# A change to a kernel

A Trainium2 kernel in raw Bass. Each change is traced through the code before it is run; then its result is given, and at the end why.

## The inputs

From the reference program:

~~~python
D_MODEL = 1024
BATCH = 1
SEQ = 256
DEPTH = 2
HEAD_DIM = 64
ROPE_THETA = 10000.0
EPS = 1e-6
SWA_WIDTH = D_MODEL // 2
SWA_Q_HEADS = SWA_WIDTH // HEAD_DIM
SWA_KV_HEADS = SWA_Q_HEADS // 4
SWA_GROUP = SWA_Q_HEADS // SWA_KV_HEADS
WINDOW = 128
BLOCK = 128
DIFF_V_DIM = 2 * HEAD_DIM
DIFF_WIDTH = D_MODEL - SWA_WIDTH
DIFF_HEADS = DIFF_WIDTH // DIFF_V_DIM
MIX_WIDTH = SWA_WIDTH + DIFF_WIDTH
COL_QA = SWA_Q_HEADS * HEAD_DIM
COL_KA = SWA_KV_HEADS * HEAD_DIM
COL_VA = SWA_KV_HEADS * HEAD_DIM
COL_QD = DIFF_HEADS * 2 * HEAD_DIM
COL_KD = DIFF_HEADS * 2 * HEAD_DIM
COL_VD = DIFF_HEADS * DIFF_V_DIM
IN_COLS = COL_QA + COL_KA + COL_VA + COL_QD + COL_KD + COL_VD
SPLITS = [COL_QA, COL_QA + COL_KA, COL_QA + COL_KA + COL_VA,
          COL_QA + COL_KA + COL_VA + COL_QD,
          COL_QA + COL_KA + COL_VA + COL_QD + COL_KD]
D_FF = 3584
N_EXPERTS = 8
TOP_K = 2
MOE_ROWS = 256
N_DENSE = (DEPTH + 1) // 2
N_MOE = DEPTH // 2
N_MOD = 6
def setup_inputs(seed: int = 0) -> dict:
    key = jax.random.key(seed)
    ks = jax.random.split(key, 24)
    f32 = jnp.float32
    nrm = lambda k, shape, s: jax.random.normal(k, shape, f32) * s
    D, F, E = D_MODEL, D_FF, N_EXPERTS
    return {
        "x": nrm(ks[0], (BATCH, SEQ, D), 1.0),
        "c": nrm(ks[1], (BATCH, D), 1.0),
        "positions": jnp.broadcast_to(jnp.arange(SEQ, dtype=jnp.int32)[None, :], (BATCH, SEQ)),
        "ada_w": nrm(ks[2], (DEPTH, D, N_MOD * D), D ** -0.5),
        "ada_b": nrm(ks[3], (DEPTH, N_MOD * D), 0.02),
        "norm_mix_g": 1.0 + nrm(ks[4], (DEPTH, D), 0.02),
        "norm_ffn_g": 1.0 + nrm(ks[5], (DEPTH, D), 0.02),
        "w_in": nrm(ks[6], (DEPTH, D, IN_COLS), D ** -0.5),
        "w_out": nrm(ks[7], (DEPTH, MIX_WIDTH, D), MIX_WIDTH ** -0.5),
        "sink": nrm(ks[8], (DEPTH, SWA_Q_HEADS), 0.5),
        "lam_q1": nrm(ks[9], (DEPTH, HEAD_DIM), 0.1),
        "lam_k1": nrm(ks[10], (DEPTH, HEAD_DIM), 0.1),
        "lam_q2": nrm(ks[11], (DEPTH, HEAD_DIM), 0.1),
        "lam_k2": nrm(ks[12], (DEPTH, HEAD_DIM), 0.1),
        "subln_g": 1.0 + nrm(ks[13], (DEPTH, DIFF_V_DIM), 0.02),
        "ffn_w_gate": nrm(ks[14], (N_DENSE, D, F), D ** -0.5),
        "ffn_w_up": nrm(ks[15], (N_DENSE, D, F), D ** -0.5),
        "ffn_w_down": nrm(ks[16], (N_DENSE, F, D), F ** -0.5),
        "router_w": nrm(ks[17], (N_MOE, D, E), D ** -0.5),
        "moe_w_gate": nrm(ks[18], (N_MOE, E, D, F), D ** -0.5),
        "moe_w_up": nrm(ks[19], (N_MOE, E, D, F), D ** -0.5),
        "moe_w_down": nrm(ks[20], (N_MOE, E, F, D), F ** -0.5),
        "final_g": 1.0 + nrm(ks[21], (D,), 0.02),
    }
def setup_inputs(seed=0):
    import zlib
    import numpy as np
    out = dict(_drawn_inputs(seed))
    spreads = {}
    factors = {'norm_mix_g': 2.72,
     'sink': 64.0,
     'lam_q1': 4.274,
     'lam_q2': 2.974,
     'subln_g': 3.343,
     'final_g': 7.581}
    for name, (base, spread) in spreads.items():
        noise = np.random.default_rng([zlib.crc32(name.encode()), seed]).standard_normal(out[name].shape)
        drawn = base * np.exp(spread * noise) if base else spread * noise
        out[name] = __import__('jax').numpy.asarray(drawn.astype(out[name].dtype))
    for name, factor in factors.items():
        out[name] = (out[name] * factor).astype(out[name].dtype)
    return out
~~~

## The kernel

This version passes the check below. Parts that the changes do not touch are left out, as marked.

~~~python
import collections
import math
from contextlib import ExitStack
import numpy as np
import concourse.bass as bass
from concourse import mybir
ALU = mybir.AluOpType
ACT = mybir.ActivationFunctionType
AX_X = mybir.AxisListType.X
F32 = mybir.dt.float32
F32R = mybir.dt.float32r
I32 = mybir.dt.int32
U32 = mybir.dt.uint32
P = 128
D = 1024
SEQ = 256
DEPTH = 2
NT = SEQ // P
KD = D // P
HEAD = 64
# ... lines 21 to 30 left out
N_EXP = 8
# ... lines 32 to 39 left out
IN_CHUNKS = 5
OUT_CHUNKS = 2
ADA_CHUNKS = 12
RING = 3
SPARE = (RING, RING + 1)
ADA_FIRST = 4
ADA_LATER = [[(layer, n) for n in range(ADA_FIRST, ADA_CHUNKS)] for layer in range(DEPTH)]
ADA_STEP = [0, 1, 2, 3, 4, 5, 6, 7]
ADA_DENSE = [(1, n) for n in range(ADA_FIRST)]
# ... lines 49 to 55 left out
IN_ORDER = [(0, 0), (1, 0), (0, 1), (1, 1)] + [(c, t) for c in range(2, IN_CHUNKS) for t in range(NT)]
IN_BANK = [0, 1, 2, 3, 4, 5, 6, 7, 0, 1]
OUT_ORDER = [(0, 0), (1, 0), (0, 1), (1, 1)]
OUT_BANK = {(0, 0): 2, (1, 0): 4, (0, 1): 3, (1, 1): 5}
# ... lines 60 to 66 left out
NPH = 4
WIDE = (1024, 1024, 1024, 512)
HU = 256
# ... lines 70 to 76 stand in the diff
SLOT_PASSES = ("A", "ABX", "X", "AX", "X", "AB", "A", "A")
GROUPS = ((0,), (1, 2), (3, 4), (5, 6), (7,))
OVER_PASSES = "AB"
# ... lines 80 to 88 left out
MOST = max(GROUP_CAP)
GROUP_AT = [0, max(GROUP_CAP[0::2])]
ROWS_WIDE = GROUP_AT[1] + max(GROUP_CAP[1::2])
UNIT_BANKS = {"A": (0, 1), "B": (2, 3), "X": (4,)}
# ... lines 93 to 110 left out
def chunk_order():
    order = []
    for s, n in STEPS:
        order += [("gu", s, n, i) for i in range(GU_CHUNKS[n])]
        for t, m in ended_by(s, n):
            order += [("down", t, m, i) for i in range(DOWN_CHUNKS[m])]
    return order
def plan_chunks():
    queue, loads, before, plan = list(FIRST_USE), [0] * RAWS, [None] * RAWS, {}
    for g, chunk in enumerate(chunk_order()):
# ... lines 121 to 126 left out
        before[b] = g
    return plan, before[ROWS_BUF]
CHUNK_PLAN, ROWS_FREE = plan_chunks()
N_CHUNKS = len(CHUNK_PLAN)
# ... lines 131 to 142 left out
Signals = collections.namedtuple(
    "Signals", "loaded used silu act turned copied pick gathered rows y stored")
class MainSlot:
    def __init__(self, s):
        j = GROUP_OF[s]
        self.s, self.passes, self.rows_at = s, SLOT_PASSES[s], GROUP_AT[j % 2] + SLOT_BASE[s] - GROUP_BASE[j]
        self.down_at, self.down_free, self.starts = DOWN_AT[s], DOWN_FREE[s], s not in SHARES_BANK
    def at(self, n):
        return STEPS.index((self.s, n)) + 1
    def buffer(self, *chunk):
        return CHUNK_PLAN[(chunk[0], self.s, *chunk[1:])][1]
    def loaded(self, *chunk):
        return 32 * CHUNK_PLAN[(chunk[0], self.s, *chunk[1:])][2]
    def used(self, *chunk):
        return CHUNK_PLAN[(chunk[0], self.s, *chunk[1:])][0] + 1
# ... lines 158 to 171 left out
def tiles_of(n):
    return (1, 0) if n == 2 * DEPTH else (0, 1)
# ... lines 174 to 180 left out
def plan_ring():
    loads, holder, plan = [0] * (RING + 2), [None] * (RING + 2), {}
    def put(name, slot, holds):
        plan[name] = (slot, holder[slot], loads[slot] + 16)
        loads[slot] += 16
        holder[slot] = holds
    def mixer(layer, at):
        for c in range(IN_CHUNKS) if layer else range(2, IN_CHUNKS):
            put(("in", layer, c), (at + c) % RING, ("split", IN_BASE[layer] + 2 * c + 2))
        last = (at + IN_CHUNKS) % RING
        put(("out", layer, 0), last, ("split", OUT_BASE[layer] + 2))
# ... lines 192 to 198 stand in the diff
        put(("ada", 0, n), n % 2, ("ada", n + 1))
    for c in range(2):
        put(("in", 0, c), 2, ("split", 2 * c + 2))
    mixer(0, ADA_FIRST)
# ... lines 203 to 206 left out
    for (of, n), slot in zip(ADA_DENSE, ADA_DENSE_SLOT):
        put(("ada", of, n), slot, ("ada", ADA_CHUNKS * of + n + 1))
# ... lines 209 to 211 left out
def build(nc, x_in, c_in, positions, inv_freq, ada_w, ada_b, mix_g, ffn_g, w_in, w_out, sink,
# ... lines 213 to 215 left out
    with ExitStack() as ctx:
# ... lines 217 to 221 left out
        def place(name, shape, dtype, at=None):
            words = int(np.prod(shape[1:]))
            size = words * 4
            return nc.alloc_sbuf_tensor_at(name, shape, dtype, offset=region(size) if at is None else at)
# ... lines 226 to 233 left out
        spare = {slot: raw[r] for slot, r in zip(SPARE, (3, 5))}
# ... lines 235 to 253 left out
        fing = place("fing", [P, D], F32)
# ... lines 255 to 262 left out
        lamv = place("lamv", [P, 4, DEPTH * HEAD], F32, at + 13312)
        subg = place("subg", [P, DEPTH, P], F32, at + 15360)
# ... lines 265 to 277 left out
        pick = place("pick", [P, NT, MOST], F32, at_pick)
# ... lines 279 to 281 left out
        ident = place("ident", [P, P], F32)
        iota_row = place("iota_row", [P, MOST], F32)
        ones = place("ones", [P, P], F32)
        before = place("before", [P, P], F32)
# ... lines 286 to 294 left out
        sinks = place("sinks", [P, DEPTH * N_WIN], F32)
        negsink = place("negsink", [P, DEPTH * N_WIN], F32)
        lams = place("lams", [P, 2, DEPTH], F32)
        lame = place("lame", [P, 2, DEPTH], F32)
        neglam = place("neglam", [P, DEPTH], F32)
        subgs = place("subgs", [P, DEPTH, P], F32)
# ... lines 301 to 306 stand in the diff
        modc = place("modc", [P, DEPTH, 6, KD], F32)
        A = place("A", [P, DEPTH, 2, KD], F32)
        half_neg = place("half_neg", [P, 8], F32)
# ... lines 310 to 377 left out
        y_rows = nc.dram_tensor("y_rows_of_slots", (OVER_BASE + MAX_OVER * OVER_CAP, D), F32, kind="Internal").ap()
        y_over = y_rows[OVER_BASE:].rearrange("(o p) n -> o p n", p=OVER_CAP)
        assert top[0] <= nc.sbuf_usable_end, top[0]
        ps = ctx.enter_context(nc.psum_tensor("ps", [P, 8, 512], F32))
# ... lines 382 to 392 left out
        ada_used, mod_ready, cols_ps, cols_ready = sem("ada_used"), sem("mod_ready"), sem("cols_ps"), sem("cols_ready")
        gate_mix, gate_ff = sem("gate_mix"), sem("gate_ff")
        sq_done, ms_done, rstd_done, xn_done = sem("sq_done"), sem("ms_done"), sem("rstd_done"), sem("xn_done")
# ... lines 396 to 405 left out
        router_ready, shift_ps, logit_ps = sem("router_ready"), sem("shift_ps"), sem("logit_ps")
        ffn_sq, xt_ps, xt_done = sem("ffn_sq"), sem("xt_ps"), sem("xt_done")
        first_gathered, first_rows = sem("first_gathered"), sem("first_rows")
# ... lines 409 to 417 left out
        main = signals("m_", m_loaded)
# ... lines 419 to 480 left out
        def held(slot):
            return W[:, slot, :] if slot < RING else spare[slot][:]
        def halves(hslot):
            return (Hg[:, hslot, :], Lg[:, hslot, :]) if hslot < 2 else (Hd[:], Ld[:])
        def straight_parts(kind, layer, c):
            base = IN_BASE[layer] + 2 * c + (IN_PARTS if kind == "out" else 0)
            n = PART if kind == "out" or c < IN_CHUNKS - 1 else PART // 2
            i = c + (IN_CHUNKS if kind == "out" else 0)
            hslot = 2 if (kind, c) == ("out", 1) else i % 2
            for h in range(2):
                if hslot == 2:
                    freed = 0
                elif i >= 2:
                    freed = base + h - 3
                elif layer:
# ... lines 496 to 498 left out
                yield base + h, plan[(kind, layer, c)][0], hslot, h * n, n, freed
# ... lines 500 to 507 left out
        def _(sp):
            def free(holder):
                if holder is None:
                    return
                what, value = holder
                if what == "ada":
                    sp.wait_ge(ada_used, value)
                elif what == "parts":
# ... lines 516 to 519 left out
            def load(name, dst, src):
                slot, holder, _ = plan[name]
                free(holder)
                sp.dma_start(dst, src).then_inc(w_loaded[slot], 16)
            def ada(chunks):
                for layer, n in chunks:
                    slot = plan[("ada", layer, n)][0]
                    load(("ada", layer, n), held(slot).rearrange("p (k n) -> p k n", k=2),
# ... lines 528 to 540 left out
            def columns_in(layer):
                for c in range(IN_CHUNKS) if layer else range(2, IN_CHUNKS):
                    n = 512 if c < IN_CHUNKS - 1 else 256
                    slot = plan[("in", layer, c)][0]
                    load(("in", layer, c), W[:, slot, 0:KD * n].rearrange("p (k n) -> p k n", k=KD),
                         in_v[layer, :, :, 512 * c:512 * c + n])
            def columns_out(layer, c):
                slot = plan[("out", layer, c)][0]
                load(("out", layer, c), W[:, slot, :].rearrange("p (k n) -> p k n", k=KD),
                     out_v[layer, :, :, 512 * c:512 * c + 512])
            def mixer(layer):
# ... lines 552 to 557 stand in the diff
                with sp.Fori(0, NB) as j:
                    for c in range(2):
                        value = j * PARTS + (FF_BASE[0] - PARTS + 2 * c + 2)
# ... lines 561 to 573 left out
            def load_chunk(z, sig, e, kind, n, i):
                b = z.buffer(kind, n, i)
                if kind == "gu":
                    per = CH // (2 * WIDE[n])
                    dst = gu_view(raw[b], n)
                    for g, view in enumerate((moe_gate_v, moe_up_v)):
                        src = view[bass.ds(e, 1), :, per * i:per * i + per, 1024 * n:1024 * n + WIDE[n]]
                        sp.dma_start(dst[:, :, g, :], src.rearrange("a p k n -> p (a k) n")).then_inc(
                            sig.loaded[b], 16)
                else:
                    dst = raw[b][:].rearrange("p (j n) -> p j n", n=D)
                    for h in range(2):
                        src = moe_down_v[bass.ds(e, 1), 2 * n + i, :, 2 * h:2 * h + 2, :]
# ... lines 587 to 603 stand in the diff
                    with sp.Fori(0, MAX_OVER) as o:
                        used = sp.value_load(table[0:1, 1, bass.ds(o, 1)], min_val=0, max_val=1)
                        with sp.If(used > 0):
                            e = sp.value_load(table[0:1, 0, bass.ds(o + N_EXP, 1)], min_val=0, max_val=N_EXP - 1)
                            z = OverSlot(o)
                            for p, (kind, n, i) in enumerate(OVER_ORDER):
                                if p < OVER_RING:
                                    sp.wait_ge(main.used, ROWS_FROM)
                                else:
                                    sp.wait_ge(over.used, z.used(*OVER_ORDER[p - OVER_RING]))
                                load_chunk(z, over, e, kind, n, i)
# ... lines 615 to 623 stand in the diff
                        sp.wait_ge(main.stored, STORED[LAST])
                        sp.dma_start(done_mark[0:1, :], inv_freq[0:1, 0:1]).then_inc(y_early, 16)
                    if s not in expert:
# ... lines 627 to 629 left out
                    g, b, _, prior = CHUNK_PLAN[(kind, s, n, i)]
                    if prior is None:
                        first_free(b)
                    else:
                        sp.wait_ge(main.used, prior + 1)
                    load_chunk(MainSlot(s), main, expert[s], kind, n, i)
# ... lines 636 to 646 left out
            sp.wait_ge(ada_used, ADA_CHUNKS)
# ... lines 648 to 651 left out
            for i in range(2 * NT):
                t, cols = tiles_of(2 * DEPTH)[i // 2], slice(512 * (i % 2), 512 * (i % 2) + 512)
# ... lines 654 to 657 left out
        def _(pool):
            pool.memset(ident[:], 0.0).then_inc(setup_done, 1)
            pool.memset(mask[:], 0.0).then_inc(setup_done, 1)
            pool.memset(ones[:], 1.0).then_inc(setup_done, 1)
            pool.memset(half_neg[:], -0.5).then_inc(setup_done, 1)
            pool.wait_ge(setup_done, 4)
            pool.affine_select(out=ident[:], in_=ident[:], compare_op=ALU.not_equal, fill=1.0, base=0,
                               pattern=[[-1, P]], channel_multiplier=1).then_inc(setup_done, 1)
            pool.affine_select(out=before[:], in_=ones[:], compare_op=ALU.is_gt, fill=0.0, base=0,
# ... lines 667 to 677 left out
            pool.affine_select(out=tri[:], in_=ones[:, 0:(N_EXP + 1) * N_EXP].rearrange("p (e n) -> p e n", n=N_EXP),
# ... lines 679 to 693 left out
            for layer in range(DEPTH):
# ... lines 695 to 709 left out
            pool.wait_ge(main.used, ROWS_FREE + 1)
# ... lines 711 to 719 left out
        def _(act):
# ... lines 721 to 814 left out
            def dense():
# ... lines 816 to 853 left out
                def last():
# ... lines 855 to 873 left out
            def silu(sig, z, n):
                a, b = wide_passes(z.passes), 2 if n < NPH - 1 else 1
                act.wait_ge(sig.used, z.used("gu", n, GU_CHUNKS[n] - 1))
# ... lines 877 to 881 left out
                i.then_inc(sig.silu, 1)
            def turned_units(sig, z, n):
                j = 4 if n < NPH - 1 else 2
                act.wait_ge(sig.turned, z.at(n))
# ... lines 886 to 892 left out
                i.then_inc(sig.copied, 1)
            def modulated_rows(sig, count, at, n, banks):
                act.wait_ge(sig.gathered, count)
# ... lines 896 to 898 left out
                a.then_inc(sig.rows, 1)
            def modulated_group(j, banks):
                modulated_rows(main, j, GROUP_AT[j % 2], GROUP_CAP[j], banks)
            def store_rows(sig, z, to):
                act.wait_ge(sig.y, z.s + 1)
                for c in z.passes:
                    r = pass_row(z.passes, c)
                    for h in range(STORES[c]):
                        n, w = PASS_ROWS[c], D // STORES[c]
                        src = ysbX[n * h:n * h + n, :] if c == "X" else ysb[n * h:n * h + n, z.down_at[c][0] - 5, :]
                        act.dma_start(to(r, n, slice(w * h, w * h + w)), src).then_inc(sig.stored, 16)
            def store_main(s):
                store_rows(main, MainSlot(s),
                           lambda r, n, cols: y_rows[SLOT_BASE[s] + r:SLOT_BASE[s] + r + n, cols])
            def step(s, n):
                z = MainSlot(s)
# ... lines 915 to 921 left out
                silu(main, z, n)
                turned_units(main, z, n)
# ... lines 924 to 939 left out
            def experts():
                act.wait_ge(gate_ff, 8 * 16 * DEPTH)
                for k in range(KD):
                    if k % 2 == 0:
                        act.wait_ge(first_gathered, k // 2 + 1)
# ... lines 945 to 976 left out
            act.dma_start(fing[:], final_g.partition_broadcast(P)).then_inc(late_loaded, 16)
# ... lines 978 to 980 left out
                act.dma_start(dst, src).then_inc(bias_loaded, 16)
            attention(0)
# ... lines 983 to 989 stand in the diff
            square(1, 0)
            high_part(FF_BASE[0], plan["dense"], 0, 2)
# ... lines 992 to 1022 left out
        def _(dve):
            step = Count(dve_step)
            def then(instruction):
                dve.wait_ge(dve_step, step.mark(instruction))
# ... lines 1027 to 1032 left out
            def straight(kind, layer, c):
                for q, wslot, hslot, off, n, _ in straight_parts(kind, layer, c):
                    low(q, wslot, hslot, off, n)
            def low_of(kind, layer, c, h):
                low(*list(straight_parts(kind, layer, c))[h][:-1])
# ... lines 1038 to 1058 left out
            def differences():
                dve.wait_ge(consts_loaded, CONSTS)
                for i in range(2):
                    then(dve.tensor_tensor(lamv[:, 2 * i, :], lamv[:, 2 * i, :], lamv[:, 2 * i + 1, :], ALU.mult))
                    last = dve.reduce_sum(lams[:, i, :], lamv[:, 2 * i, :].rearrange("p (l n) -> p l n", l=DEPTH), AX_X)
                last.then_inc(lam_dot, 1)
                dve.wait_ge(lam_exp, 1)
                then(dve.tensor_tensor(neglam[:], lame[:, 1, :], lame[:, 0, :], ALU.subtract))
                for layer in range(DEPTH):
# ... lines 1068 to 1078 left out
            def mod_round(layer, r):
                dve.wait_ge(ada_used, ADA_CHUNKS * layer + 4 * r + 4)
                dve.wait_ge(bias_loaded, 192 if layer else 64)
                bank = 7 if (layer, r) == (1, 0) else 2
                dve.tensor_tensor(modrow[:, r, :], ps[:, bank, :], modrow[:, r, :], ALU.add).then_inc(mod_ready, 1)
            def lead_round(n):
                rows, block, cols = lead_block(n)
                s, a = LEAD[n]
                dve.wait_ge(ada_used, n + 1)
# ... lines 1088 to 1139 left out
            def normal(n, i):
                t = tiles_of(n)[i]
                dve.wait_ge(rstd_done, NT * n + i + 1)
                if n < 4:
                    dve.tensor_scalar(xn[:, t, :], x[:, t, :], rstd[:, t:t + 1], None, ALU.mult).then_inc(xn_done, 1)
                else:
                    for h in range(2):
                        cols = slice(512 * h, 512 * h + 512)
                        dve.scalar_tensor_tensor(out=xn[:, t, cols], in0=x[:, t, cols], scalar=rstd[:, t:t + 1],
                                                 in1=fing[:, cols], op0=ALU.mult, op1=ALU.mult).then_inc(out_ready, 1)
# ... lines 1150 to 1165 left out
            def rope(layer, c, t):
# ... lines 1167 to 1176 left out
                bank = ps[:, IN_BANK[j], :]
                last = None
                for col, heads, tile in ROPE_GROUPS[c]:
# ... lines 1180 to 1191 left out
                    last = dve.tensor_tensor(qk[:, t, tile * P:tile * P + heads * HEAD],
                                             rope_a[:, 0:heads * HEAD], rope_b[:, 0:heads * HEAD], ALU.add)
                    if tile == 4:
                        for h in range(2):
                            at = (tile + 1) * P + (1 - h) * HEAD
                            last = dve.tensor_tensor(qk[:, t, at:at + HEAD], rope_a[:, h * HEAD:h * HEAD + HEAD],
                                                     rope_b[:, h * HEAD:h * HEAD + HEAD], ALU.add)
                for col, n, to in V_GROUPS[c]:
                    last = dve.tensor_copy(v[:, t, to:to + n], bank[:, col:col + n])
                last.then_inc(rope_done, 1)
# ... lines 1202 to 1294 left out
            def dense():
# ... lines 1296 to 1333 left out
                def last():
# ... lines 1335 to 1364 left out
            def picks_of(j):
                then(dve.tensor_scalar(rel[:], dest_f[:], -float(GROUP_BASE[j]), None, ALU.add))
                if j == 1:
                    dve.wait_ge(first_gathered, KD // 2)
                else:
                    dve.wait_ge(main.gathered, j - 1)
                picks(rel, GROUP_CAP[j], then).then_inc(main.pick, 1)
            def gated(sig, z, n):
                a, b = wide_passes(z.passes), 2 if n < NPH - 1 else 1
                dve.wait_ge(sig.silu, z.at(n))
# ... lines 1375 to 1380 left out
                i.then_inc(sig.act, 1)
            def output_rows(sig, z):
                a = wide_passes(z.passes)
                dve.wait_ge(sig.used, z.used("down", NPH - 1, 0))
                if "X" in z.passes:
                    bank, col = z.down_at["X"]
                    i = dve.tensor_tensor(ysbX[:], ps[:, bank, col:col + HU], gateX[:], ALU.mult)
                if a:
                    bank = z.down_at["A"][0]
# ... lines 1390 to 1392 left out
            def output_main(s):
                if s:
                    dve.wait_ge(main.stored, STORED[s])
                output_rows(main, MainSlot(s)).then_inc(main.y, 1)
# ... lines 1397 to 1409 left out
            def overflow():
                any_over = dve.value_load(table[0:1, 1, 0:1], min_val=0, max_val=1)
                with dve.If(any_over > 0):
                    with dve.Fori(0, MAX_OVER) as o:
                        used = dve.value_load(table[0:1, 1, bass.ds(o, 1)], min_val=0, max_val=1)
                        with dve.If(used > 0):
                            z = OverSlot(o)
                            dve.wait_ge(main.gathered, len(GROUPS) - 1)
# ... lines 1418 to 1420 left out
                            picks(over_rel, OVER_CAP, half_picked).then_inc(over.pick, 1)
                            dve.wait_ge(over.pick, o + 1)
# ... lines 1423 to 1426 left out
                            dve.wait_ge(main.stored, STORED[LAST])
# ... lines 1428 to 1430 left out
            def gates_of_rows():
                dve.wait_ge(gate_ff, 8 * 16 * DEPTH)
# ... lines 1433 to 1439 left out
            def experts():
# ... lines 1441 to 1448 left out
                dve.wait_ge(main.used, MainSlot(LAST).used("down", NPH - 1, 0))
# ... lines 1450 to 1456 left out
            def last_slot():
                for i in range(2 * NT):
                    t, h = tiles_of(2 * DEPTH)[i // 2], i % 2
# ... lines 1460 to 1464 left out
                normal(2 * DEPTH, 0)
                last_mean(1)
                normal(2 * DEPTH, 1)
            def last_mean(i):
                t = tiles_of(2 * DEPTH)[i]
# ... lines 1470 to 1482 left out
            def ffn_mean(t):
                dve.wait_ge(ffn_sq, 2 * t + 2)
                dve.tensor_scalar(ms[:, t:t + 1], ssq_half[:, t, 1:2], ssq_half[:, t, 0:1], EPS,
                                  ALU.add, ALU.add).then_inc(ms_done, 1)
            def router():
# ... lines 1488 to 1494 stand in the diff
                then(dve.scalar_tensor_tensor(out=lg[:, t, :], in0=ps[:, LOGIT_BANK[t], 0:N_EXP], scalar=rstd[:, t:t + 1],
                                              in1=shift_logits[:], op0=ALU.mult, op1=ALU.add))
# ... lines 1497 to 1506 left out
            def places():
# ... lines 1508 to 1513 left out
                for t in range(NT):
                    i = dve.tensor_scalar(pick[:, t, 0:n], iota_row[:, 0:n], wtmp[:, t, N_EXP - 1:N_EXP], -1.0,
                                          ALU.subtract, ALU.is_equal)
                i.then_inc(main.pick, 1)
# ... lines 1518 to 1523 left out
            def rows_of_tokens():
# ... lines 1525 to 1532 left out
                then(dve.reduce_sum(order[:], above[:], AX_X))
                then(dve.tensor_tensor(is_rank[:], order[:].unsqueeze(1).broadcast_to(wide),
                                       numbers.unsqueeze(2).broadcast_to(wide), ALU.is_equal))
                for w, of in ((0, cap), (1, first)):
                    then(dve.tensor_tensor(of_rank[:], is_rank[:].rearrange("p r e -> p e r"),
                                           by_rank[:, w, :].unsqueeze(1).broadcast_to(wide), ALU.mult))
                    then(dve.reduce_sum(of[:], of_rank[:], AX_X))
# ... lines 1540 to 1545 left out
                then(dve.reduce_sum(over_at[:], ranked[:], AX_X))
# ... lines 1547 to 1559 left out
                for t in range(NT):
                    i = dve.reduce_sum(dest_f[:, t, :], chosen_row[:, t], AX_X)
# ... lines 1562 to 1564 left out
            def expert_table():
# ... lines 1566 to 1569 left out
                dve.reduce_sum(tabf[:, 0, 0:N_EXP], of_rank[:], AX_X)
# ... lines 1571 to 1578 left out
                then(dve.reduce_sum(tabf[:, 0, N_EXP:N_EXP + MAX_OVER], sel[:], AX_X))
# ... lines 1580 to 1680 left out
            dve.wait_ge(gate_mix, 8 * 16 * DEPTH)
# ... lines 1682 to 1685 left out
            ffn_mean(0)
            mixed(1, 2)
            mod_columns(3)
            router()
            normal(3, 0)
# ... lines 1691 to 1698 stand in the diff
            experts()
            dve.wait_ge(late_loaded, 32)
            last_slot()
        @block.tensor
        def _(pe):
            def ada_chunk(layer, n, bank=2):
                slot, _, loaded = plan[("ada", layer, n)]
                r, q = n // 4, n % 4
                pe.wait_ge(w_loaded[slot], loaded)
                if q == 0 and layer + r:
                    pe.wait_ge(mod_ready, 3 * layer + r)
                for kk in range(2):
                    k = 2 * q + kk
                    for g in range(4):
                        mm = pe.matmul(ps[32 * g:32 * g + 32, bank, :], c_rep[:, k, :],
                                       held(slot)[:, kk * 2048 + g * 512:kk * 2048 + g * 512 + 512],
                                       start=(k == 0), stop=(k == KD - 1))
                mm.then_inc(ada_used, 1)
# ... lines 1717 to 1722 stand in the diff
                pe.wait_ge(w_loaded[slot], loaded)
                if s and a:
                    pe.wait_ge(tr_copied, 2)
                rows = lead_block(n)[0]
                for kk in range(KD):
                    for g in range(4):
                        at = kk * 512 + g * P
                        mm = pe.matmul(rows[32 * g:32 * g + 32, :], c_rep[:, kk, :], W[:, slot, at:at + P],
                                       start=(kk == 0), stop=(kk == KD - 1))
                mm.then_inc(ada_used, 1)
            def lead_columns(n):
# ... lines 1734 to 1738 left out
                pe.transpose(cols, block, ident[:]).then_inc(cols_ps if n == 3 else lead_turned, 1)
            def lead_project(q, units):
# ... lines 1741 to 1744 left out
                for c, t in units:
# ... lines 1746 to 1753 left out
                    elif q == 3:
                        mm.then_inc(lead_ps if t else proj_ps, 1)
            def mod_columns(n):
                pe.wait_ge(mod_ready, (1, 3, 4, 6)[n])
                for _, r, bank in COLUMN_ROUNDS[n]:
                    for i in range(4):
                        mm = pe.transpose(ps[:, bank, i * P:i * P + P], modrow[:, r, i * P:i * P + P], ident[:])
                mm.then_inc(cols_ps, 1)
            def turn_rows_of(n, i):
                t, q = i // 2, i % 2
                pe.wait_ge(xn_done, {0: 0, 2: 2, 3: 4, 5: 6}[n] + t + 1) if n % 3 != 1 else None
                for kk in range(4):
                    at = (4 * q + kk) * P
                    mm = pe.transpose(turned_rows(n, i)[:, kk, :], xn[:, t, at:at + P], ident[:])
# ... lines 1768 to 1775 left out
            def project(kind, layer, c, t, ks=range(KD)):
                n = 3 * layer + (1 if kind == "out" else 0)
                parts = list(straight_parts(kind, layer, c))
                hslot, width = parts[0][2], parts[0][4] // 4
                hi, lo = (h[:, 0:KD * width].rearrange("p (k n) -> p k n", k=KD) for h in halves(hslot))
                bank = OUT_BANK[(c, t)] if kind == "out" else IN_BANK[IN_ORDER.index((c, t))]
                if kind == "in":
# ... lines 1783 to 1786 left out
                for k in ks:
# ... lines 1788 to 1791 left out
                    mm = three(ps[:, bank, 0:width], hTh[:, k, tok], hTl[:, k, tok], hi[:, k, :], lo[:, k, :],
# ... lines 1793 to 1795 left out
                if t == 0 and KD - 1 in ks:
                    mm.then_inc(proj_ps if kind == "in" else wo_ps, 1)
            def attention(layer):
                pe.wait_ge(rope_done, 2 * IN_CHUNKS * (layer + 1))
                for m in range(QK_TILES // 2):
# ... lines 1801 to 1803 left out
                    for h in range(2):
                        for t in range(NT):
                            mm = pe.transpose(ps[:, 2 + m % 2, h * SEQ + t * P:h * SEQ + t * P + P],
                                              qk[:, t, (2 * m + h) * P:(2 * m + h) * P + P], ident[:])
# ... lines 1808 to 1886 left out
            def turn(i, b, one_bank):
# ... lines 1888 to 1890 left out
                for n in range(2):
                    mm = pe.transpose(turn_bank(i, one_bank)[:, n * P:n * P + P], act_sb[:, i % 2, n * P:n * P + P],
                                      ident[:])
                mm.then_inc(at_ps, 1)
            def down(i, ns, b, is_first, is_last=False):
# ... lines 1896 to 1909 left out
                elif is_last and i == 1:
                    mm.then_inc(tile_ps, 1)
            def dense():
# ... lines 1913 to 1923 left out
                def one(b):
# ... lines 1925 to 1942 left out
                def last():
# ... lines 1944 to 1968 left out
                with pe.Fori(0, NB - 2) as j:
                    one(j + 1)
                last()
            def turn_x(i):
                t, q = i // 2, i % 2
                pe.wait_ge(x_mixed, 5 + i)
                for kk in range(4):
                    at = (4 * q + kk) * P
                    mm = pe.transpose(ps[:, i, kk * P:kk * P + P], x[:, t, at:at + P], ident[:])
# ... lines 1978 to 1986 stand in the diff
                    if k % 4 == 0:
                        pe.wait_ge(xt_done, 2 * t + k // 4 + 1)
# ... lines 1989 to 1991 left out
            def positions_of(t):
                pe.wait_ge(chosen_ready, t + 1)
                at = [slice(i * N_EXP, i * N_EXP + N_EXP) for i in range(3)]
                for i, stationary in enumerate(((before, ones, ones), (None, before, ones))[t]):
                    if stationary is not None:
                        mm = pe.matmul(ps[:, 5, at[i]], stationary[:], chosen[:, t, :], start=(t == 0 and i == 0),
# ... lines 1998 to 2013 stand in the diff
                    for t in range(NT):
                        mm = pe.matmul(gathered_at(n, banks, k), xn[:, t, k * P:k * P + P], pick[:, t, 0:n],
                                       start=(t == 0), stop=(t == NT - 1))
                mm.then_inc(sig.gathered, 1)
            def unit_sums(sig, z, n, between=None):
# ... lines 2019 to 2021 left out
                for i in range(GU_CHUNKS[n]):
                    buffer = z.buffer("gu", n, i)
                    pe.wait_ge(sig.loaded[buffer], z.loaded("gu", n, i))
                    if sig is main and (z.s, n) == (0, 0):
                        pe.wait_ge(first_rows, i + 1)
                    weights = gu_view(raw[buffer], n)
                    waited = i > 0 or (n == 0 and (sig is over or z.s == 0))
                    for c, b in parts:
                        bank, r = UNIT_BANKS[c][b], z.rows_at + pass_row(z.passes, c)
                        if not waited and bank in TURN_AT.values():
                            pe.wait_ge(sig.copied, z.at(n) - 1)
# ... lines 2033 to 2036 left out
                        for kk in range(per):
                            k = per * i + kk
                            for q in range(4):
                                g, at32 = q // parts32, r + 32 * (q % parts32)
                                at = w * (groups * b + g)
                                mm = pe.matmul(
                                    ps[32 * q:32 * q + 32, bank, 0:2 * w].rearrange("p (g n) -> p g n", g=2),
# ... lines 2044 to 2049 stand in the diff
                pe.wait_ge(sig.act, z.at(n))
                j = 4 if n < NPH - 1 else 2
                for c in z.passes:
                    for q in range(j // 2 if c == "X" else j):
                        src = m_actX[:, q * P:q * P + P] if c == "X" else (
                            m_act[:, 2 * (c == "B") + q // 2, (q % 2) * P:(q % 2) * P + P])
                        mm = pe.transpose(ps[:, TURN_AT[c], q * P:q * P + P], src, ident[:])
                mm.then_inc(sig.turned, 1)
            def down_sums(sig, z, n):
                pe.wait_ge(sig.copied, z.at(n))
                if n == 0 and z.down_free:
                    pe.wait_ge(main.y, z.down_free)
                if n == NPH - 1 and not z.starts:
                    pe.wait_ge(main.y, z.s)
                for i in range(DOWN_CHUNKS[n]):
                    buffer = z.buffer("down", n, i)
                    pe.wait_ge(sig.loaded[buffer], z.loaded("down", n, i))
                    for c in z.passes:
                        rows = PASS_ROWS[c]
                        w = rows * D // P
                        bank, col = z.down_at[c]
                        for j in range(4):
# ... lines 2072 to 2074 left out
                            elif n < NPH - 1:
# ... lines 2076 to 2078 left out
                            for quarter in range(4):
                                g, half = quarter // (rows // 32), quarter % (rows // 32)
                                mm = pe.matmul(ps[32 * quarter:32 * quarter + 32, bank, col:col + w],
# ... lines 2082 to 2085 left out
                    mm.then_inc(sig.used, 1)
            def step(s, n):
                z, j = MainSlot(s), GROUP_OF[s]
                def next_rows():
                    gather(main, j + 2, GROUP_CAP[j + 1], GATHER_BANKS[j])
                def last_picks():
                    pe.wait_ge(pick_last, 1)
                    for t in range(NT):
                        mm = pe.transpose(ps[:, 2, t * P:t * P + P], pickw[:, t, :], ident[:])
                    mm.then_inc(turned_pick, 1)
                if j and (s, n) == (GROUPS[j][0], 0):
                    pe.wait_ge(main.rows, j)
                ends = n == NPH - 1 and s == GROUPS[j][-1]
                unit_sums(main, z, n, (next_rows if s < LAST else last_picks) if ends else None)
                for t, m in step_before(s, n):
                    down_sums(main, MainSlot(t), m)
                turn_units(main, z, n)
                if n == NPH - 1 and s >= LAST - 1:
                    down_sums(main, z, n)
            def overflow():
                any_over = pe.value_load(table[0:1, 1, 0:1], min_val=0, max_val=1)
                with pe.If(any_over > 0):
                    with pe.Fori(0, MAX_OVER) as o:
                        used = pe.value_load(table[0:1, 1, bass.ds(o, 1)], min_val=0, max_val=1)
                        with pe.If(used > 0):
                            z = OverSlot(o)
                            pe.wait_ge(main.y, LAST)
                            pe.wait_ge(main.rows, len(GROUPS) - 1)
# ... lines 2114 to 2118 left out
                                unit_sums(over, z, n)
                                down_sums(over, z, n - 1)
                                turn_units(over, z, n)
# ... lines 2122 to 2128 stand in the diff
                        overflow()
                    step(s, n)
                pe.wait_ge(pick_copied, 1)
                pe.wait_ge(y_last, 1)
                for i in range(4):
                    t, h = tiles_of(2 * DEPTH)[i // 2], i % 2
# ... lines 2135 to 2139 left out
            pe.transpose(ps[:, 3, 0:VECS], vecrows[:], ident[0:VECS, 0:VECS]).then_inc(vec_ps, 1)
# ... lines 2141 to 2147 left out
            keep(18, 2)
# ... lines 2149 to 2187 left out
            keep(7, 4)
            project("in", 1, 1, 0, range(0, 4))
            pe.wait_ge(cols_ready, 3)
            turn_rows_of(3, 2)
            turn_rows_of(3, 3)
            project("in", 1, 1, 0, range(4, KD))
# ... lines 2194 to 2208 stand in the diff
        "router_w", "moe_w_gate", "moe_w_up", "moe_w_down", "final_g"]
def kernel(**inputs):
    import concourse.bacc as _bacc
# ... lines 2212 to 2216 left out
    for name in _INS:
        a = np.ascontiguousarray(data[name])
        arrays[f"in_{name}_dram"] = a
        args.append(nc.dram_tensor(f"in_{name}_dram", a.shape, mybir.dt.from_np(a.dtype), kind="ExternalInput").ap())
    out = nc.dram_tensor("out_0_dram", (1, SEQ, D), F32, kind="ExternalOutput").ap()
# ... lines 2222 to 2224 left out
~~~

## The check

Each version is built for the chip and then run in the instruction-level simulator with its race detector on. The run must end, and the outputs must be finite and agree with the reference within bounds. A version can fail by a data race, a semaphore race, a deadlock, NaN or inf, wrong values, a read of memory that it has not written, or a refusal by the build. The simulator fills memory that was never written with NaN and refuses most reads of bytes that still belong to an earlier tile.

## Change 1, to the kernel above

~~~diff
--- before.py
+++ after.py
@@ -70,7 +70,8 @@
 GU_CHUNKS = (4, 4, 4, 2)
 DOWN_CHUNKS = (2, 2, 2, 1)
 RAWS = 9
-FIRST_USE = (0, 1, 3, 5, 2, 4, 6, 7, 8)
+EARLY = 2
+FIRST_USE = (5, 0, 1, 3, 2, 4, 6, 7, 8)
 ROWS_BUF = 8
 ROWS_FROM = 147
 SLOT_RANK = (0, 1, 6, 3, 7, 2, 4, 5)
@@ -192,7 +193,7 @@
         for slot in SPARE:
             holder[slot] = ("parts", IN_BASE[layer] + IN_PARTS)
         one, two = (last + 1) % RING, (last + 2) % RING
-        for slot, (of, n) in zip((one, two) + SPARE + (one, two, last, one), ADA_LATER[layer]):
+        for slot, (of, n) in zip((one, two) + SPARE + (one, two, last, SPARE[0]), ADA_LATER[layer]):
             put(("ada", of, n), slot, ("ada", ADA_CHUNKS * of + n + 1))
         put(("out", layer, 1), RING - 1, ("split", OUT_BASE[layer] + 4))
     for n in range(ADA_FIRST):
@@ -301,6 +302,7 @@
         rw = place("rw", [P, KD, N_EXP], F32)
         rwA = place("rwA", [P, KD, N_EXP], F32)
         rwS = place("rwS", [P, KD, N_EXP], F32)
+        rw_shift = place("rw_shift", [P, N_EXP], F32)
         shift_logits = place("shift_logits", [P, N_EXP], F32)
         tri = place("tri", [P, N_EXP + 1, N_EXP], F32)
         by_rank = place("by_rank", [P, 2, N_EXP], F32)
@@ -552,6 +554,8 @@
                 columns_in(layer)
                 columns_out(layer, 0)
                 ada(ADA_LATER[layer])
+                if layer:
+                    early_chunks()
                 columns_out(layer, 1)
             def dense():
                 gate_v, up_v, down_v = dense_v
@@ -587,17 +591,15 @@
                         sp.dma_start(dst[:, 2 * h:2 * h + 2, :], src.rearrange("a p j n -> p (a j) n")).then_inc(
                             sig.loaded[b], 16)
             def first_free(r):
-                if r < 2:
-                    sp.wait_ge(ada_used, 2 * ADA_CHUNKS)
+                if r in (5, 0, 1, 3):
+                    sp.wait_ge(ada_used, ADA_CHUNKS + ADA_FIRST + {5: 4, 0: 5, 1: 6, 3: 8}[r])
                 elif r == 2:
                     sp.wait_ge(hi_done, OUT_BASE[1] + 4)
                     sp.wait_ge(lo_done, OUT_BASE[1] + 4)
                 elif r in (4, 6):
                     sp.wait_ge(parts_used, OUT_BASE[1] + 2)
-                elif r in (7, 8):
+                else:
                     sp.wait_ge(parts_used, OUT_BASE[1] + 4)
-                else:
-                    sp.wait_ge(ada_used, ADA_CHUNKS + ADA_FIRST + 4)
             def overflow():
                 any_over = sp.value_load(table[0:1, 1, 0:1], min_val=0, max_val=1)
                 with sp.If(any_over > 0):
@@ -615,9 +617,13 @@
                             sp.wait_ge(over.used, z.used(*OVER_ORDER[-1]))
                             sp.wait_ge(over.stored, o * 80 + 64)
                             sp.dma_start(over_mark[0:1, :], inv_freq[0:1, 0:1]).then_inc(over.stored, 16)
+            def early_chunks():
+                for kind, s, n, i in chunk_order()[:EARLY]:
+                    first_free(CHUNK_PLAN[(kind, s, n, i)][1])
+                    load_chunk(MainSlot(s), main, N_EXP - 1, kind, n, i)
             def experts():
                 expert = {0: N_EXP - 1}
-                for kind, s, n, i in chunk_order():
+                for kind, s, n, i in chunk_order()[EARLY:]:
                     if (kind, s, n, i) == ("gu", LAST, 0, 0):
                         overflow()
                     if (kind, s, n, i) == ("gu", LAST, 3, 0):
@@ -983,7 +989,7 @@
             straight("out", 0, 1)
             turned_high(1, 2)
             turned_high(1, 3)
-            act.wait_ge(ada_used, ADA_FIRST + 4)
+            act.wait_ge(ada_used, ADA_CHUNKS)
             high_part(FF_BASE[0], plan["dense"], 0, 0)
             high_part(FF_BASE[0], plan["dense"], 0, 1)
             act.wait_ge(late_loaded, 32)
@@ -1488,7 +1494,8 @@
                 dve.wait_ge(late_loaded, 32)
                 for to, by in ((rwA, A[:, 1, 1, :]), (rwS, modc[:, 1, 3, :])):
                     i = dve.tensor_tensor(to[:], rw[:], by.unsqueeze(2).broadcast_to([P, KD, N_EXP]), ALU.mult)
-                i.then_inc(router_ready, 1)
+                then(i)
+                dve.reduce_sum(rw_shift[:], rwS[:].rearrange("p k e -> p e k"), AX_X).then_inc(router_ready, 1)
             def chosen_of(t):
                 dve.wait_ge(logit_ps, t + 1)
                 dve.wait_ge(rstd_done, NT * 3 + t + 1)
@@ -1691,8 +1698,8 @@
             mixed(1, 3)
             dve.wait_ge(shift_ps, 1)
             then(dve.tensor_copy(shift_logits[:], ps[:, 7, 0:N_EXP]))
+            ffn_mean(1)
             chosen_of(0)
-            ffn_mean(1)
             chosen_of(1)
             normal(3, 1)
             places()
@@ -1717,6 +1724,9 @@
             def keep(n, bank):
                 for _ in range(n):
                     pe.matmul(ps[:, bank, 0:P], ident[:], ident[:], start=True, stop=True)
+            def keep_wide(n, bank):
+                for _ in range(n):
+                    pe.matmul(ps[:, bank, 0:2 * P], ident[:], fing[:, 0:2 * P], start=True, stop=True)
             def lead_chunk(n):
                 s, a = LEAD[n]
                 slot, _, loaded = plan[("ada", 0, n)]
@@ -1978,9 +1988,7 @@
                 mm.then_inc(xt_ps, 1)
             def shift_sums():
                 pe.wait_ge(router_ready, 1)
-                for k in range(KD):
-                    mm = pe.matmul(ps[:, 7, 0:N_EXP], ones[:], rwS[:, k, :], start=(k == 0), stop=(k == KD - 1))
-                mm.then_inc(shift_ps, 1)
+                pe.matmul(ps[:, 7, 0:N_EXP], ones[:], rw_shift[:], start=True, stop=True).then_inc(shift_ps, 1)
             def logits(t):
                 tok = slice(t * P, t * P + P)
                 for k in range(KD):
@@ -1998,16 +2006,16 @@
                                        stop=(t == 1 or i == 0), skip_group_check=True)
                 if t:
                     mm.then_inc(pos_ps, 1)
-            def first_gather():
+            def first_gather(i):
                 n = GROUP_CAP[0]
-                pe.wait_ge(xn_done, 2 * (DEPTH + 1) + 2)
-                pe.wait_ge(main.pick, 1)
-                for k in range(KD):
+                if i == 0:
+                    pe.wait_ge(xn_done, 2 * (DEPTH + 1) + 2)
+                    pe.wait_ge(main.pick, 1)
+                for k in (2 * i, 2 * i + 1):
                     for t in range(NT):
                         mm = pe.matmul(first_row(k), xn[:, t, k * P:k * P + P], pick[:, t, 0:n],
                                        start=(t == 0), stop=(t == NT - 1))
-                    if k % 2:
-                        mm.then_inc(first_gathered, 1)
+                mm.then_inc(first_gathered, 1)
             def gather(sig, count, n, banks):
                 pe.wait_ge(sig.pick, count)
                 for k in range(KD):
@@ -2044,6 +2052,8 @@
                                     hX[:, k, at32:at32 + 32], weights[:, kk, :, at:at + w],
                                     start=(k == 0), stop=(k == KD - 1), skip_group_check=True)
                     mm.then_inc(sig.used, 1)
+                    if sig is main and (z.s, n) == (0, 0) and i < 2:
+                        first_gather(i + 2)
                     if i == 0 and between is not None:
                         between()
             def turn_units(sig, z, n):
@@ -2122,7 +2132,8 @@
                             down_sums(over, z, NPH - 1)
                             pe.wait_ge(over.y, o + 1)
             def experts():
-                first_gather()
+                first_gather(0)
+                first_gather(1)
                 for s, n in STEPS:
                     if (s, n) == (LAST, 0):
                         pe.wait_ge(table_ready, 1)
@@ -2194,15 +2205,16 @@
             for c, t in IN_ORDER[2:]:
                 project("in", 1, c, t)
             mixed(1)
+            keep_wide(1, 1)
             shift_sums()
             logits(0)
             turn_x(3)
+            keep_wide(1, 1)
             logits(1)
-            keep(8, 1)
             positions_of(0)
-            keep(6, 1)
+            keep_wide(2, 1)
             positions_of(1)
-            keep(6, 1)
+            keep_wide(2, 1)
             experts()
 _INS = ["x", "c", "positions", "inv_freq", "ada_w", "ada_b", "norm_mix_g", "norm_ffn_g", "w_in", "w_out",
         "sink", "lam_q1", "lam_k1", "lam_q2", "lam_k2", "subln_g", "ffn_w_gate", "ffn_w_up", "ffn_w_down",
~~~

### Trace

1. Hunks in order.
 - Constants: `EARLY = 2`; `FIRST_USE` starts 5, 0, 1, 3.
 - Ring plan: the eighth later ada chunk moves from slot `one` to `SPARE[0]` (`raw[3]`).
 - New tile `rw_shift`, [128, 8] fp32.
 - SP: `early_chunks()` in layer 1's mixer; new `first_free` values; `experts` starts at chunk 2.
 - ACT: the `ada_used` wait goes from 8 to 12.
 - DVE: `then(i)` and a `reduce_sum` before `router_ready`; `ffn_mean(1)` ahead of `chosen_of(0)`.
 - PE: `keep_wide` on bank 1 reading `fing`; one shift matmul in bank 7; `first_gather` in four parts, two inside `unit_sums`; new places for the fillers.

2. Ring slots. Layer 0 has `at = 4`, so `last = (4+5) % 3 = 0`, `one = 1`, `two = 2`. Chunks j = 0..7 take 1, 2, 3, 4, 1, 2, 0, 3. Slot 3 is loaded for j = 2 and again for j = 7, whose holder is `("ada", 7)`. That is exactly the use count of chunk n = 6, so the second load follows the reads of the first. PE takes slot and loaded count from the same plan, and `held(3)` gives `raw[3]`.

3. Does anything still think the spares are free at 8? `act.wait_ge(ada_used, ADA_FIRST + 4)` became 12, the value after j = 7 of layer 0. Can ACT hang there? `straight("out", 0, 1)` precedes the wait, and SP issues that load after all `ada(ADA_LATER[0])` loads, so SP is past them. The eighth load needs only `ada_used` 7. The PE place of that chunk is not printed; no printed line makes it depend on the ACT work after the wait.

4. Layer 1 release values. Chunk (1, 4+j) raises `ada_used` to 12+4+j+1. `SPARE[1]` is `raw[5]`, used by j = 3: value 20, matching `{5: 4}`. `raw[3]` is last used by j = 7: 24, matching `3: 8`. For buffers 0 and 1 the values 21 and 22 are j = 4 and j = 5, the last uses of `one` and `two`. This needs `one = 0`, `two = 1`, `last = 2`; the layer 1 `at` and the W-to-raw overlay are left out. The rule for buffer 2, which waits for the split of the last out chunk in slot `RING - 1 = 2`, agrees with that layout.

5. Does the early wait block SP before `columns_out(1, 1)`? The first two chunks go to buffers 5 and 0 and wait for 20 and 21. Under that layout the out chunk's own holder is j = 6 in slot 2, value 23. SP had to reach 23 there already, so 21 adds no cycle.

6. Chunk bookkeeping. `chunk_order()[:2]` is `gu 0 0 0` and `gu 0 0 1`; expert 7 matches `expert = {0: N_EXP - 1}`. Each raises `loaded[b]` by 2 × 16 = 32, as `32 * CHUNK_PLAN[...][2]` expects. Chunks 2 and 3 wait for 22 and 24. Buffers 7 and 8 fall in `else` with the same value as before. The list is skipped by exactly two, so none loads twice. At overflow, `ROWS_FROM = 147` is 7 × 21 chunks, all of slots 0..6, so the buffer permutation does not matter there.

7. Router. `then(i)` waits for the completion of the `rwS` multiply before `reduce_sum` reads it through `p k e -> p e k`, which keeps partitions in dim 0. The DVE DRAIN alone would not make this safe; the semaphore does. `router_ready` comes from the reduction, later than both multiplies. The sum over 8 values of k and then over partitions equals the old eight accumulated matmuls up to fp32 rounding. `rw_shift` costs 32 bytes a partition; the SBUF total cannot be formed.

8. `ffn_mean(1)` earlier. It waits `ffn_sq` 4, produced from x after `mixed(1, 3)`, which precedes it on DVE. Could the producer need `chosen_of(0)`? The producer's order is left out; the printed squares need only x. `ms_done` still increments in tile order, since `ffn_mean(0)` is earlier.

9. `keep_wide` operands. Output is 256 fp32 = 1 KiB, inside bank 1; both operands are fp32 in SBUF. Is `fing` loaded without a PE wait? ACT waits `late_loaded` 32 before `square(1, 0)`, and DVE waits 32 for the same count before using `fing` in the final norm, so 32 covers it. PE reaches layer 1 through `xn_done`, downstream of those squares. The read is ordered by that chain.

10. Bank 1. `turn_x(i)` writes `ps[:, i, ...]`, so `turn_x(1)` fills bank 1, and the copy out is marked by `xt_done`. The filler before `logits(1)` follows `logits(0)`, which at k = 4 waits `xt_done >= 2`: bank 1 is then copied out. The fillers around `positions_of` are later still.

11. The first filler stands right after `mixed(1)`, before `logits(0)` has waited. Is bank 1 copied out there? The calls to `turn_x(0..2)` and any wait in `mixed(1)` are left out. `turn_x(2)` would wait `x_mixed` 7, set by DVE `mixed(1, 2)` after `ffn_mean(0)`, which waits `ffn_sq` 2; whether the copy precedes that is not printed. This stays the one open place: if nothing orders it, PE overwrites transposed x under a reader, a bank conflict.

12. Split gather. The PE order is gathers 0, 1, chunk 0, gather 2, chunk 1, gather 3, chunk 2. Chunk i waits `first_rows >= i + 1`, needing gather i only: chunk 0 needs 1, chunk 2 needs 3, chunk 3 needs 4. All are issued before. ACT waits `first_gathered` 1..4 in order; DVE `picks_of(1)` waits 4, so `pick` is not overwritten under gather 3.

13. Do gathers 2 and 3 clear open sums in banks 0 and 1 by `start`? Slot 0 has pass A, `UNIT_BANKS["A"] = (0, 1)`. The earlier version wrote those banks in chunk 0 after `first_rows` 1 alone, while later gathered rows could still be unread; had gathers 2 or 3 lain there, that would have been a conflict and lost rows. So their banks are elsewhere, and the zero region is per bank.

14. Weighing. Slots, release counts, gather order and router all close on printed lines. The riskiest access is the first `keep_wide(1, 1)`, before `logits(0)`'s `pe.wait_ge(xt_done, ...)`; its ordering rests on `mixed(1)`, out of view. For the later fillers that wait closes bank 1. With no fault established, the forecast is a pass, a bank 1 race being the main alternative.

Verdict before the run: it passes the check (chance of passing: 66 in 100).

### Result

The version failed with a data race.

~~~text
PsumBankConflict: PSUM bank conflict (core 0): PE WRITE(ps) and the earlier Activation READ(ps) both use PSUM bank 1, partitions 0-31, and nothing orders them: the earlier instruction is Activation instruction #308 and engine PE is only synchronized with Activation instructions through #307.
Prior Instruction I-2571 : ACT Activation wait:S[xt_ps]>=2 out=[dt.float32@xT_97_set+1024:[[2048, 128], [256, 4], [1, 128]]] in=[dt.float32@ps_set+512:[[4096, 128], [1, 512]], 0, 1, 0] func=ActivationFunctionType.Copy  update:S[xt_done]++1
Current Instruction I-6570 :  PE Matmult out=[dt.float32@ps_set+512:[[4096, 128], [1, 256]]] in=[dt.float32@fing_79_set:[[1024, 128], [1, 256]], dt.float32@ident_105_set:[[128, 128], [1, 128]]] start_tensor_calc=True stop_tensor_calc=True tile_size=(128, 128) tile_position=(0, 0) 
~~~

## Trying a fix

Step 11 left this place open. The message's PE write of `ps` bank 1, 256 wide from `fing`, is that filler; the earlier Activation #308, which waits `xt_ps` 2, is the copy of `turn_x(1)`. A repair can supply `xt_done` 2 before the write.

~~~diff
--- before.py
+++ after.py
@@ -2206,4 +2206,5 @@
                 project("in", 1, c, t)
             mixed(1)
+            pe.wait_ge(xt_done, 2)
             keep_wide(1, 1)
             shift_sums()
~~~

The copy that reads bank 1 raises `xt_done` to 2, so the filler now starts after it; `logits(0)` already needs that count, and the later fillers follow it. The new risk is a cycle, if the left-out ACT order puts that copy behind work that needs `shift_ps`; nothing printed suggests this. A race in the early loads or the split gather, hidden until now, is the larger risk, and a pass is more likely. Chance of passing: 82 in 100.

The patched version passed the check.

The pass confirms that the wait orders the first filler behind the ACT copy of bank 1 and closes no cycle; the patched version was not run on a chip. The patch cures the fault and keeps every filler. It gives up the filler's, and so `shift_sums()`'s, freedom to run before that copy is done. A filler bank with no open reader would also do. `EARLY`, the slot move and the split gather were not tested alone.

## Why change 1 failed

The deciding rule is from the Trainium skill's PSUM page: two engines must not be in one bank and quadrant at once. Before the change the printed bank 1 fillers came after `logits(1)`, so the `xt_done` wait in `logits(0)` protected them. A chip could raise `PSUM_COLLISION`, and unread x could be overwritten (not run).

The trace in hindsight. Step 11 found the exact place, "Is bank 1 copied out there?", then left it open, and step 14 turned that into "With no fault established, the forecast is a pass". An order that no line had shown was thus assumed.

The printed lines led further. `logits(0)` consumes the copies of `turn_x(0)` and `turn_x(1)`, and from the filler on only `turn_x(3)` is called, so both transposes precede the filler. Step 10 had already named `xt_done` as the mark of the copy, with the covering wait in `logits`. The `x_mixed` path of step 11, through `ffn_sq` 2, does not cover the bank 1 copy: the message has PE synchronized with Activation instructions only through #307, and that copy is #308.

Step 13 closed gathers 2 and 3 on the old version's good behaviour, not on a line giving `first_row`'s banks. Its conclusion fits the pass of the patched version. Step 14's claim that slots and release counts "all close on printed lines" is also too strong, since step 4 needed a layer 1 layout and a W-to-raw overlay that are left out.

To carry over. When a filler matmul is added or moved earlier, find the other engines' accesses, reads and writes alike, to the same PSUM bank and quadrants. Each earlier one needs an order that makes the filler start after its completion, and each later one must start after the filler's completion. A wait that comes only in the next call does not protect the filler.
